# A change to a kernel

A Trainium2 kernel in raw Bass. Each change is traced through the code before it is run; then its result is given, and at the end why.

## The inputs

From the reference program:

~~~python
D_MODEL = 1024
BATCH = 1
SEQ = 256
DEPTH = 2
CHUNK = 64
N_HEADS = 8
N_KV_HEADS = 2
HEAD_DIM = 64
ATTN_WIDTH = N_HEADS * HEAD_DIM
ROPE_DIM = HEAD_DIM // 4
ROPE_THETA = 500000.0
N_IDX_HEADS = 4
IDX_DIM = 64
TOPK_MAX = 256
Q_BLOCK = 128
SGU_CHUNK = 128
SGU_GROUPS = 8
SGU_WIDTH = D_MODEL - ATTN_WIDTH
SGU_GROUP_DIM = SGU_WIDTH // SGU_GROUPS
D_FF = -(-(8 * D_MODEL) // (3 * 256)) * 256
PLE_DIM = 256
ALPHA = (2 * DEPTH) ** 0.25
BETA = (8 * DEPTH) ** -0.25
LN_EPS = 1e-5
Q_COLS = N_HEADS * HEAD_DIM
KV_COLS = N_KV_HEADS * HEAD_DIM
IQ_COLS = N_IDX_HEADS * IDX_DIM
IK_COLS = IDX_DIM
IW_COLS = N_IDX_HEADS
IN_SPLITS = (Q_COLS, KV_COLS, KV_COLS, IQ_COLS, IK_COLS, IW_COLS, SGU_WIDTH, SGU_WIDTH)
IN_COLS = Q_COLS + 2 * KV_COLS + IQ_COLS + IK_COLS + IW_COLS + 2 * SGU_WIDTH
ROPE_THETA_2 = 10000.0
NORM_EPS = 1e-6
NEG_INF = -1e30
D_FF_2 = 4 * D_MODEL
MAX_POS_OFFSET = 4096
MLA_HEADS = 8
MLA_Q_RANK = 384
MLA_KV_RANK = 256
MLA_NOPE = 64
MLA_ROPE = 32
def setup_inputs(seed=0):
    out = dict(first_inputs(seed))
    for name, value in second_inputs(seed + 1).items():
        if name != "x":
            out[name + "_2"] = value
    return out
def setup_inputs(seed=0):
    import zlib
    import numpy as np
    out = dict(_drawn_inputs(seed))
    spreads = {}
    factors = {'sgu_b': 8.0,
     'sgu_ln_g': 8.0,
     'sgu_ln_b': 8.0,
     'norm_mix_2': 3.071,
     'mla_q_lat_norm_2': 8.0,
     'mla_kv_lat_norm_2': 5.66,
     'mla_q_norm_2': 8.0,
     'mla_k_norm_2': 8.0,
     'dil_q_norm_2': 8.0,
     'dil_k_norm_2': 8.0,
     'diff_q_norm_2': 8.0,
     'diff_k_norm_2': 8.0,
     'diff_lambda_2': 8.0,
     'diff_subln_2': 5.016,
     'moba_q_norm_2': 8.0,
     'moba_k_norm_2': 8.0}
    for name, (base, spread) in spreads.items():
        noise = np.random.default_rng([zlib.crc32(name.encode()), seed]).standard_normal(out[name].shape)
        drawn = base * np.exp(spread * noise) if base else spread * noise
        out[name] = __import__('jax').numpy.asarray(drawn.astype(out[name].dtype))
    for name, factor in factors.items():
        out[name] = (out[name] * factor).astype(out[name].dtype)
    return out
~~~

## The kernel

This version passes the check below. Parts that the changes do not touch are left out, as marked.

~~~python
import math
from contextlib import ExitStack
import numpy as np
import concourse.bass as bass
from concourse import mybir
F32 = mybir.dt.float32
BF16 = mybir.dt.bfloat16
I32 = mybir.dt.int32
ALU = mybir.AluOpType
ACT = mybir.ActivationFunctionType
X_ = mybir.AxisListType.X
F32R = mybir.dt.float32r
S, D = 256, 1024
SLOT = 2048
# ... lines 15 to 28 left out
def plan():
    out = []
    def all_rows(name, i, k, *cuts):
        for cols in cuts:
            out.append((name, i, (0, k), cols if isinstance(cols, list) else [cols]))
# ... lines 34 to 49 left out
    for i in range(2):
# ... lines 51 to 64 left out
        for c in range(9):
            if c < 8:
                all_rows("mlp_w1_2", i, 1024, (c * 512, c * 512 + 512))
            if i == 0 and c < 8:
                ada(*ADA[16 + c])
            if c:
# ... lines 71 to 77 stand in the diff
    return sum(b - a for a, b in cols)
def total():
    return sum((r1 - r0) * width(cols) for _, _, (r0, r1), cols in plan())
class Events:
    def __init__(self, semaphore):
        self.semaphore, self.sems, self.value, self.count = semaphore, {}, {}, {}
    def restart(self):
        self.count = {}
    def up(self, kind, *keys):
        return self._signal(kind, keys, 1)
# ... lines 88 to 96 left out
    def at(self, kind, key):
        if (kind, key) not in self.value:
            return self.sems.get(kind), 1
        return self.sems[kind], self.value[kind, key]
# ... lines 101 to 109 left out
    def up(self):
        self.n += 1
        return self.events.up(self.kind, self.n)
    def at(self):
        return self.events.at(self.kind, self.n)
class Waits:
    def __init__(self, eng):
        self.eng, self.past = eng, {}
    def wait_ge(self, sem, value):
        if self.past.get(id(sem), 0) < value:
            self.eng.wait_ge(sem, value)
            self.past[id(sem)] = value
def program(nc, W, xd, xTd, pTd, posd, pos2d, colvd, cstd, cstbd, vecd, sgwd, smalld, out):
    with ExitStack() as ctx:
# ... lines 124 to 127 left out
        with nc.sbuf_tensor("RAW", [128, NBUF, SLOT], F32) as RAW:
            pass
        WB = sb("WB", [128, NBUF, SLOT], F32R)
        X = sb("X", [128, 2, 1024])
        XTH = sb("XTH", [128, 8, 256], F32R)
        XTL = sb("XTL", [128, 8, 256], F32R)
        MIX = sb("MIX", [128, 2, 1024])
        H = sb("H", [128, 2, 3072])
# ... lines 136 to 138 left out
        MV = VEC[:, 2048:3072].rearrange("p (t n) -> p t n", t=2)
# ... lines 140 to 153 left out
        modc = sb("modc", [128, 2, 48])
# ... lines 155 to 165 left out
        banks = [ctx.enter_context(nc.psum_tensor(f"ps{i}", [128, 512], F32)) for i in range(8)]
# ... lines 167 to 186 left out
        def tok(t):
            return slice(t * 128, t * 128 + 128)
# ... lines 189 to 195 left out
        def do(part, *args):
            order.append((part, args))
        free = [(b, []) for b in range(8)]
        def take():
            return free.pop(0)
        def give(b, *events):
            free.append((b, list(events)))
# ... lines 203 to 216 left out
        for n, it in enumerate(seq):
# ... lines 218 to 223 left out
        mod_w = {}
        def uid():
            cur["id"] += 1
            return cur["id"]
# ... lines 228 to 234 left out
        def advance(most=NBUF):
            loads()
            while cur["item"] < cur["load"] and most:
                it = seq[cur["item"]]
                if it["name"] == "ada_w_2":
# ... lines 240 to 244 left out
                    if it["a"]:
                        acc_free[a] = None
                        ada_done.append((a, it["layer"], it["col"] // 512, it["id"], cur["chunk"]))
                        cur["acc"] += 1
                        if cur["acc"] >= 2 and acc_free[cur["acc"] % 2] is None:
# ... lines 250 to 264 left out
        def flush(age=1, most=9):
            while most and ada_done and cur["chunk"] >= ada_done[0][4] + age:
                most -= 1
                a, layer, c, n, _ = ada_done.pop(0)
                f = cur["sum"]
                cur["sum"] += 1
                b, fr = take()
                do("sum", f, a, layer, c, n, b, fr)
                mod_w.setdefault((layer, c // 2), []).append(("mod", f))
                acc_free[a] = [("sum", f)]
                give(b, ("mod", f))
        def chunk_items(name):
            while chunks[cur["chunk"]][0] == "ada_w_2":
                cur["chunk"] += 1
            assert chunks[cur["chunk"]][0] == name, (chunks[cur["chunk"]], name)
# ... lines 280 to 285 stand in the diff
            g = uid()
            ps = [take(), None]
# ... lines 288 to 294 stand in the diff
                assert len(its) <= cur["pairs"]
                advance()
                for t in range(2):
                    if t:
                        while guard is not None and not guard():
                            yield
                        if mid:
                            mid()
                        ps[1] = take()
                    for it in its:
                        slot(it, t)
                        if t and it is its[0]:
                            advance(1)
                        if it is not its[-1]:
                            yield
                    evac(t, ps[t][0], ("mm", (g, t)))
# ... lines 311 to 314 left out
            ps[1] = take()
            for it in its:
# ... lines 317 to 319 left out
                if it is not its[-1]:
                    yield
            for t in range(2):
                evac(t, ps[t][0], ("mm", (g, t)))
            flush()
            yield
        def linear2(name, lhs, after, evacs, mid, pad=(0, 0)):
            ia, ib = chunk_items(name), chunk_items(name)
            assert len(ia) == 2 and len(ib) == 2
            advance()
            ps = [[take(), None], [take(), None]]
            gs = uid(), uid()
            def slot(it, c, t):
# ... lines 333 to 339 stand in the diff
                    ps[0][1], ps[1][1] = take(), take()
                for it in ia:
                    slot(it, 0, t)
                    if t:
                        used(it)
                        if it is ia[0]:
                            advance(1)
                    elif it is ia[0]:
                        mid()
                evacs[0](t, ps[0][t][0], ("mm", (gs[0], t)))
# ... lines 350 to 358 left out
            for t in range(2):
                evacs[1](t, ps[1][t][0], ("mm", (gs[1], t)))
# ... lines 361 to 365 left out
        def partial(name, parts, ps, first, last, evac=None):
            its = []
            for lhs, after in parts:
                its += [(it, lhs, after) for it in chunk_items(name)]
            g = uid()
            def one(n, t):
# ... lines 372 to 378 stand in the diff
                for n in range(len(its)):
                    advance()
                    one(n, 0)
                    one(n, 1)
            else:
                assert len(its) <= cur["pairs"]
                advance()
                for t in range(2):
                    for n in range(len(its)):
# ... lines 388 to 391 left out
            return ("mm", its[-1][0]["id"])
        def alt():
            cur["turn"] += 1
            return "act" if cur["turn"] % 3 else "dve"
        def turn(srcs, after, dst, rows=128, pad=0):
            outs = []
            for a in range(0, len(srcs), 4):
                part = srcs[a:a + 4]
                b, fr = take()
                g, eng = uid(), alt()
                do("turn", g, part, dst(a, len(part)), rows, b, eng, after, fr, 0 if a else pad)
                outs.append(("turn_" + eng, g))
                give(b, outs[-1])
            return outs
        def turn_halves(srcs, after, dh, dl, t, pad=0):
            outs = []
            for a in range(0, len(srcs), 4):
                part = srcs[a:a + 4]
                b, fr = take()
# ... lines 411 to 416 stand in the diff
            return turn_halves([src[:, t, k * 128:k * 128 + 128] for k in range(n)], after, XTH, XTL, t, pad)
        def col(n):
            if cur["col"] + n > 256:
                cur["col"] = 0
            c = cur["col"]
            cur["col"] += n
# ... lines 423 to 437 left out
        def lined(gen, steps):
            for fs in steps:
                if fs is None:
# ... lines 441 to 451 left out
        def attention(units, scale, filler=None, steps=1, pads=(), first=0):
            n = len(units)
            def scores(u, pad):
                u["id"] = uid()
                u["pad"] = pad
                u["scale"] = scale
                u["ps"] = []
                offset = 0
                for segs in u["banks"]:
                    b, fr = take()
# ... lines 462 to 466 left out
                    u["ps"].append((b, fr, cols, segs))
                do("scores", u)
                nseg = sum(len(cols) for _, _, cols, _ in u["ps"])
# ... lines 470 to 504 left out
            for k in range(n + 2):
                if k < n:
                    if "bank" not in units[k]["ok"]:
                        units[k]["ok"]["bank"] = take()
                    scores(units[k], 0 if k else first)
                if 1 <= k <= n:
                    turns(units[k - 1], pads[k - 1] if k <= len(pads) else 2)
                if filler is not None:
                    for _ in range(steps if isinstance(steps, int) else steps[k]):
# ... lines 514 to 520 left out
        def normalised(ok, dst, sums, nh, dv):
            def done():
                g = uid()
                b = ok["bank"][0]
                do("normalise", g, b, dst, sums, col(nh), nh, dv, ok["op"])
                give(b, ("norm", g))
# ... lines 527 to 541 left out
        def ln_tile(key, t, after, between=None):
# ... lines 543 to 549 left out
        hn = [None, None]
        def norm_tile(t, after):
            g = uid()
            ss = col(1)
            do("norm_sq", g, t, ss, after)
            do("rsqrt", ("nt", g), ss, 1.0 / D, 1e-6, ("norm_sq", g))
            do("norm_apply", g, t, ss)
            hn[t] = ("hn", g)
        def norm_mod(layer, k, after):
            assert len(mod_w[(layer, 3 * k)]) == 2 and len(mod_w[(layer, 3 * k + 1)]) == 2
            do("mod_scale", layer, k, mod_w[(layer, 3 * k + 1)])
# ... lines 561 to 573 stand in the diff
        for i in range(2):
            vb = i * 5120
            hw = [[], []]
            def put_in(c, a, b_):
                def put(t, b, done):
                    do("hin", (i, c, t), H[:, t, a:b_], b, b_ - a, done)
                    hw[t].append(("hin", (i, c, t)))
                    give(b, hw[t][-1])
# ... lines 582 to 594 left out
            def gelus():
                for c in range(2):
                    def put(t, b, done, c=c):
                        do("gelu", (i, c, t), t, c, b, [done] + gb_free)
                        gw[t].append(("gelu", (i, c, t)))
                        give(b, gw[t][-1])
# ... lines 601 to 607 left out
            for t in range(2):
                src = ([H[:, t, j * 128:j * 128 + 128] for j in range(4)]
                       + [MIX[:, t, j * 128:j * 128 + 128] for j in range(2)]
                       + [H[:, t, 768 + j * 128:896 + j * 128] for j in range(2)] + [MIX[:, t, 256:384]])
                tw += turn_T(src, [("kd", (i, t, 1)), ("kd", (i, t, 2))] + t_pe, 0, t, pad=0 if t else 4)
            for t in range(2):
                do("sel_start", i, t)
                for par in range(2):
                    b, fr = take()
                    do("sel_score", i, t, par, b, tw, fr, e_free[par], 0 if t or par else 4)
                    give(b, ("sel_relu", (i, t, par)))
# ... lines 619 to 639 left out
            for t in range(2):
# ... lines 641 to 644 left out
                per = 2 // (t + 1)
                for a in range(0, 4, per):
# ... lines 647 to 650 left out
                    outs = [(h * 64, 64, [(n_ * (t + 1) + kb, H[:, kb, 640 + (h // 4) * 64:704 + (h // 4) * 64])
# ... lines 652 to 719 left out
            for c in range(12):
# ... lines 721 to 726 left out
                if c:
                    d = c - 1
                    r2 = 2 * (d % 4)
# ... lines 730 to 798 left out
        def qk_pair(key, x, nh, hd, hf, r0, cos, sin, w, after, sqt, box, out_):
            r = col(nh)
            def first():
# ... lines 802 to 812 left out
        for i in range(2):
# ... lines 814 to 825 left out
            if i == 0:
# ... lines 827 to 881 left out
                gs = [lambda k=k, hf=hf: gain(0, k, hf) for k in range(2) for hf in range(2)]
# ... lines 883 to 899 left out
                for t in range(2):
# ... lines 901 to 904 left out
                    per = 4 // (t + 1)
                    for a in range(0, 8, per):
# ... lines 907 to 909 left out
                        outs = [(h * 64, 64, [(n_ * (t + 1) + kb, MV[:, kb, h * 64:h * 64 + 64])
# ... lines 911 to 925 left out
            else:
# ... lines 927 to 941 left out
                gs = [lambda k=k, hf=hf: gain(1, k, hf) for k in range(2) for hf in range(2)]
# ... lines 943 to 970 left out
                for t in range(2):
# ... lines 972 to 975 left out
                    for a in (0, 2):
# ... lines 977 to 981 left out
                        outs = [(h * 128, 128, [(n_ * (t + 1) + kb, H[:, kb, 1024 + h * 128:1152 + h * 128])
# ... lines 983 to 1004 left out
            for t in range(2):
# ... lines 1006 to 1010 left out
                if i == 0:
                    for h in range(4):
                        order3 = (0, 1, 2) if h % 2 else (0, 2, 1)
                        segs = []
                        for gp in order3:
                            bs, row = (64 * (h % 2), 4 + h // 2) if gp == 2 else (64 * gp, h)
# ... lines 1017 to 1019 left out
                        outs = [(h * 64, 64, [(n_ * (t + 1) + kb, H[:, kb, 1536 + (gp * 4 + h) * 64:1600 + (gp * 4 + h) * 64])
# ... lines 1021 to 1025 left out
                else:
                    per = 2 // (t + 1)
                    for a in range(0, 4, per):
                        hh = [par + 2 * j for par in range(2) for j in range(a, a + per)]
                        segs = [(T[64 * (h % 2):64 * (h % 2) + 64, 8 + h // 2, tok(t)],
                                 T[64 * (h % 2):64 * (h % 2) + 64, 12 + h // 2, 0:nk], nk,
                                 (nk - 128, 128, maskb(B_TRI))) for h in hh]
                        outs = [(h * 64, 64, [(n_ * (t + 1) + kb, H[:, kb, 2560 + h * 64:2624 + h * 64])
                                              for kb in range(t + 1)]) for n_, h in enumerate(hh)]
                        units.append(dict(banks=[segs[0:per], segs[per:]], joint=False, diff=False, same=True, after=tw2,
                                          ok=ok, vafter=dw[5][0] + dw[5][1], sums=[SMd[t][:, h:h + 1] for h in hh],
                                          outs=outs, blocks=[c * 128 for c in range(2 * per * (t + 1))]))
            attention(units, 0.125, fill, first=3 if i else 0)
# ... lines 1039 to 1060 left out
            def put_f(c):
                def put(t, b, done):
                    do("relu2", (i, c, t), t, c, b, done, f_free[c % 2])
                    give(b, ("relu", (i, c, t)))
                return put
            for c in range(9):
# ... lines 1067 to 1073 left out
                if c:
                    d = c - 1
                    los = []
                    for hf in range(2):
                        b, fr = take()
                        g = uid()
                        r2 = 4 * (d % 2) + 2 * hf
                        do("ffn_turn", g, [GB[:, t, (d % 2) * 512 + (hf * 2 + kt) * 128:(d % 2) * 512 + (hf * 2 + kt) * 128 + 128]
                                           for kt in range(2) for t in range(2)], r2, b,
# ... lines 1083 to 1088 stand in the diff
                if c:
                    if acc4 is None:
                        acc4 = [[take(), take()], [take(), take()]]
                    part_ = (4 * (d % 2), los)
                    if d < 7:
                        ht_free[d % 2] = [partial("mlp_w2_2", [part_], acc4, d == 0, False)]
            xg = [[], []]
            if i == 0:
                mod, go = norm_mod(1, 0, [("tp", g), ("sq", (0, 7, 0)), ("sq", (0, 7, 1))])
# ... lines 1098 to 1113 left out
        up, landed, at = events.up, events.landed, events.at
# ... lines 1115 to 1118 left out
        def sync_program(eng):
# ... lines 1120 to 1128 left out
            def store(t, after):
                for e in after:
                    on.wait_ge(*at(*e))
                eng.dma_start(out[0, tok(t), :], X[:, t, :]).then_inc(*landed(f"out{t}", 0))
# ... lines 1133 to 1138 left out
        def gpsimd_program(eng):
# ... lines 1140 to 1147 left out
            def rsqrt(key, x, scale, eps, summed):
                on.wait_ge(*at("cst", 0))
                on.wait_ge(*at(*summed))
                eng.tensor_scalar(x, x, scale, eps, ALU.mult, ALU.add).then_inc(*own.up())
# ... lines 1152 to 1162 left out
            def sgu_ln(i, gw, mean, ss, nb, _):
# ... lines 1164 to 1166 left out
                for t in range(2):
                    on.wait_ge(*at("ln_ss", (i, t)))
                    eng.tensor_scalar(ss[t], ss[t], 1.0 / 512, 1e-5, ALU.mult, ALU.add).then_inc(*own.up())
# ... lines 1170 to 1178 left out
                for t in range(2):
                    x = GB[:, t, 512:1024]
                    on.wait_ge(*at("sgu_g", (i, t)))
                    eng.tensor_tensor(x, x, VEC[:, 2560:3072], ALU.add).then_inc(*up("sgu_ln", (i, t)))
# ... lines 1183 to 1198 left out
        def tensor_program(eng):
# ... lines 1200 to 1205 left out
            def mm(it, t, lhs, outs, first, last, after, fr, pad):
                for e in fr:
                    on.wait_ge(*at(*e))
                busy(outs[0][0], pad)
# ... lines 1210 to 1213 left out
                hi, lo = (WB[:, p, 0:n * w].rearrange("p (k w) -> p k w", k=n) for p in (it["high"], it["raw"]))
                for o, (b, c0, cw, key) in enumerate(outs):
                    for j in range(n):
                        xh, xl = stationary(lhs, it["a"] + j, t)
                        ps = banks[b][:, 0:cw]
                        eng.matmul(ps, xh, hi[:, j, c0:c0 + cw], start=first and j == 0, stop=False)
                        eng.matmul(ps, xh, lo[:, j, c0:c0 + cw], start=False, stop=False)
                        op = eng.matmul(ps, xl, hi[:, j, c0:c0 + cw], start=False, stop=last and j == n - 1)
                    keys = ([key] if key else []) + ([it["id"]] if t and o == len(outs) - 1 else [])
                    if keys:
                        op.then_inc(*up("mm", *keys))
            def total(f, a, layer, c, n, b, after):
# ... lines 1226 to 1233 left out
            def turn(g, srcs, dst, rows, b, by, after, fr, pad):
                for e in fr:
                    on.wait_ge(*at(*e))
                busy(b, pad)
                on.wait_ge(*at("cst", 0))
                for e in after:
                    on.wait_ge(*at(*e))
                for j, src in enumerate(srcs):
                    op = eng.transpose(banks[b][0:rows, j * 128:j * 128 + 128], src, ident)
                op.then_inc(*up("tp", g))
            def halves(g, srcs, dh, dl, b, after, fr, pad):
# ... lines 1245 to 1253 stand in the diff
                    on.wait_ge(*at(*e))
                busy(b, pad)
                for e in after:
                    on.wait_ge(*at(*e))
                for n_, h in enumerate((par, par + 2)):
                    op = eng.matmul(banks[b][:, n_ * nk:n_ * nk + nk], T[64 * par:64 * par + 64, 6 + h // 2, tok(t)],
# ... lines 1260 to 1270 left out
            def gain(g, layer, k, hf, b, after, fr, _):
# ... lines 1272 to 1274 left out
                for j in range(4):
                    c = 24 * k + 16 + hf * 4 + j
                    op = eng.transpose(banks[b][:, j * 128:j * 128 + 128],
                                       modc[:, layer, c:c + 1].to_broadcast([128, 128]), ident)
                op.then_inc(*up("gain_mm", g))
            def scores(u):
                for k, (b, fr, cols, segs) in enumerate(u["ps"]):
# ... lines 1282 to 1288 left out
                for n in range(max(len(segs) for _, _, _, segs in u["ps"])):
                    for b, _, cols, segs in u["ps"]:
# ... lines 1291 to 1293 left out
                for k, (b, _, cols, segs) in enumerate(u["ps"]):
# ... lines 1295 to 1306 left out
            def values(u, b, fr):
# ... lines 1308 to 1313 left out
                for c0, dv, lst in u["outs"]:
# ... lines 1315 to 1318 left out
            parts = dict(mm=mm, sum=total, turn=turn, halves=halves, ffn_turn=ffn_turn, modulate=modulate,
# ... lines 1320 to 1323 left out
        def scalar_program(eng):
            on = Waits(eng)
            def act(dst, src, f, **k):
                return eng.activation(dst, src, f, **k)
            eng.dma_start(GBT, xTd.rearrange("p (k n) -> p k n", k=8)).then_inc(*landed("xT", 0))
            def split(it, after):
# ... lines 1330 to 1333 left out
                act(WB[:, it["high"], 0:w], RAW[:, it["raw"], 0:w], ACT.Copy).then_inc(*up("wh", n))
            def x0(t):
                on.wait_ge(*at("xT", 0))
                act(XTH[:, :, tok(t)], GBT[:, :, tok(t)], ACT.Copy).then_inc(*up("xh0", t))
            def setup():
# ... lines 1339 to 1343 left out
                act(COS[:, :, :], trig[:, 3, :, :], ACT.Sin, bias=cst[:, C_HPI:C_HPI + 1], scale=-1.0
                    ).then_inc(*up("trig", 0))
            def turn(g, srcs, dst, rows, b, by, _, __, ___):
                if by == "act":
                    on.wait_ge(*at("tp", g))
                    act(dst, bank4(b, len(srcs), rows), ACT.Copy).then_inc(*up("turn_act", g))
            def halves(g, srcs, dh, dl, b, _, __, ___):
                on.wait_ge(*at("tp", g))
                act(dh, bank4(b, len(srcs)), ACT.Copy).then_inc(*up("th", g))
            def ffn_turn(g, srcs, r2, b, _, after):
                on.wait_ge(*at("tp", g))
                for e in after:
# ... lines 1356 to 1376 stand in the diff
                    on.wait_ge(*at(*e))
                act(dst, banks[b][:, 0:w], ACT.Copy).then_inc(*up("hin", key))
            def lat(key, dst, b, w, after):
                for e in after:
                    on.wait_ge(*at(*e))
                act(dst, banks[b][:, 0:w], ACT.Copy).then_inc(*up("lat", key))
# ... lines 1383 to 1386 left out
            def sel_score(i, t, par, b, _, __, after, ___):
# ... lines 1388 to 1392 left out
            def sgu_ln(i, gw, mean, ss, nb, after):
                for e in after:
                    on.wait_ge(*at(*e))
                for t in range(2):
# ... lines 1397 to 1400 left out
                    act(SQ[:, 0:512], GB[:, t, 512:1024], ACT.Copy, accum_out=mean[t]).then_inc(*up("ln_sum", (i, t)))
                for t in range(2):
# ... lines 1403 to 1407 left out
                    act(SQ[:, 0:512], GB[:, t, 512:1024], ACT.Square, bias=mean[t], accum_out=ss[t]
                        ).then_inc(*up("ln_ss", (i, t)))
                for t in range(2):
                    on.wait_ge(*at("ln_nb", (i, t)))
                    act(GB[:, t, 512:1024], GB[:, t, 512:1024], ACT.Identity, bias=nb[t], scale=ss[t]
                        ).then_inc(*up("ln_x", (i, t)))
            def p_split(i, after):
# ... lines 1415 to 1417 left out
                act(PTH[:, :, :], PR, ACT.Copy).then_inc(*up("ph", i))
            def soft(u):
# ... lines 1420 to 1424 left out
                for q, (b, _, cols, _) in enumerate(u["ps"]):
                    for c, nk, o in cols:
                        bias = u["nb"][:, 0:1] if u["joint"] else u["nb"][:, k:k + 1]
# ... lines 1428 to 1432 left out
            def ple(key, t, c, b, after):
                for e in after:
                    on.wait_ge(*at(*e))
                act(GB[:, t, c * 512:c * 512 + 512], banks[b][:, :], ACT.Copy).then_inc(*up("ple", key))
            def gate(key, t, c, b, done, _):
                on.wait_ge(*at(*done))
                act(MIX[:, t, c * 512:c * 512 + 512], banks[b][:, :], ACT.Sigmoid).then_inc(*up("gate", key))
# ... lines 1440 to 1453 left out
            def norm_sq(g, t, ss, after):
                for e in after:
                    on.wait_ge(*at(*e))
                act(MIX[:, t, :], X[:, t, :], ACT.Square, accum_out=ss).then_inc(*up("norm_sq", g))
# ... lines 1458 to 1464 left out
            def mla_k(t, b, done, after):
# ... lines 1466 to 1469 left out
                act(k3[:, :, 0:64], banks[b][:, :].rearrange("p (h d) -> p h d", h=8), ACT.Copy).then_inc(*up("mla_k", t))
# ... lines 1471 to 1474 left out
            def gain(g, layer, k, hf, b, _, __, after):
# ... lines 1476 to 1478 left out
                act(VG[:, k, hf * 512:hf * 512 + 512], banks[b][:, :], ACT.Copy).then_inc(*up("gain", g))
            def diff_out(t, b, r, op, after):
                on.wait_ge(*at(*op))
                act(MIX[:, t, 0:512], banks[b][:, :], ACT.Copy).then_inc(*up("diff_cp", t))
# ... lines 1483 to 1485 left out
                act(SCR[:, 0:512], MIX[:, t, 0:512], ACT.Square).then_inc(*up("diff_sq", t))
            parts = dict(split=split, x0=x0, setup=setup, turn=turn, halves=halves, ffn_turn=ffn_turn,
                         modulate=modulate, hin=hin, lat=lat, gelu=gelu, sel_score=sel_score, sgu_ln=sgu_ln,
# ... lines 1489 to 1493 left out
        def vector_program(eng):
            on = Waits(eng)
            own = Own(events, "dve_own")
            def split(it, _):
                n, w = it["id"], it["n"] * it["w"]
                on.wait_ge(*at("wh", n))
                eng.tensor_tensor(WB[:, it["raw"], 0:w], RAW[:, it["raw"], 0:w], WB[:, it["high"], 0:w].bitcast(F32),
                                  ALU.subtract).then_inc(*up("wl", n))
# ... lines 1502 to 1505 left out
            def setup():
# ... lines 1507 to 1525 left out
                eng.tensor_scalar(kk, ang, 1 / (2 * math.pi), MAGIC, ALU.mult, ALU.add).then_inc(*own.up())
                on.wait_ge(*own.at())
                eng.tensor_scalar(kk, kk, -MAGIC, None, ALU.add).then_inc(*own.up())
                on.wait_ge(*own.at())
                eng.scalar_tensor_tensor(out=rr, in0=kk, scalar=-C1, in1=ang, op0=ALU.mult, op1=ALU.add
                                         ).then_inc(*own.up())
                on.wait_ge(*own.at())
                eng.scalar_tensor_tensor(out=ab, in0=kk, scalar=-C2, in1=rr, op0=ALU.mult, op1=ALU.add
                                         ).then_inc(*own.up())
                on.wait_ge(*own.at())
                eng.scalar_tensor_tensor(out=rr, in0=kk, scalar=-C3, in1=ab, op0=ALU.mult, op1=ALU.add
# ... lines 1537 to 1542 left out
            def ada(it, after):
# ... lines 1544 to 1549 left out
                for j in range(4):
                    kt = it["a"] + j
                    if kt == 0:
                        op = eng.tensor_scalar(ACC[:, a, :], view[:, j, :], cond[:, kt:kt + 1], None, ALU.mult)
                    else:
                        on.wait_ge(*at("ada", (n, j - 1) if j else it["prev"]))
                        op = eng.scalar_tensor_tensor(out=ACC[:, a, :], in0=view[:, j, :], scalar=cond[:, kt:kt + 1],
                                                      in1=ACC[:, a, :], op0=ALU.mult, op1=ALU.add)
                    op.then_inc(*up("ada", (n, j)))
            def total(f, a, layer, c, n, b, _):
                on.wait_ge(*at("colv", 0))
                on.wait_ge(*at("sum", f))
                eng.tensor_tensor(modc[:, layer, c * 4:c * 4 + 4], banks[b][:, 0:4],
                                  colv[:, K_ADAB + layer * 48 + c * 4:K_ADAB + layer * 48 + c * 4 + 4], ALU.add
                                  ).then_inc(*up("mod", f))
            def turn(g, srcs, dst, rows, b, by, _, __, ___):
                if by == "dve":
                    on.wait_ge(*at("tp", g))
                    eng.tensor_copy(dst, bank4(b, len(srcs), rows)).then_inc(*up("turn_dve", g))
            def halves(g, srcs, dh, dl, b, _, __, ___):
                on.wait_ge(*at("th", g))
                eng.tensor_tensor(dl, bank4(b, len(srcs)), dh.bitcast(F32), ALU.subtract).then_inc(*up("tl", g))
            def ffn_turn(g, srcs, r2, b, _, __):
                on.wait_ge(*at("th", g))
                eng.tensor_tensor(HTL[:, r2:r2 + 2, :], banks[b][:, :].rearrange("p (n q) -> p n q", n=2),
                                  HTH[:, r2:r2 + 2, :].bitcast(F32), ALU.subtract).then_inc(*up("tl", g))
            def mod_scale(layer, k, scaled):
                scl = modc[:, layer, 24 * k + 8:24 * k + 16]
                for e in scaled:
                    on.wait_ge(*at(*e))
                on.wait_ge(*at("colv", 0))
# ... lines 1581 to 1601 stand in the diff
                n = nh * 2 * hf
                assert n <= 512
                P4 = SCR[:, 0:n].rearrange("p (h a f) -> p h a f", h=nh, a=2)
                Q4 = SCR[:, 512:512 + n].rearrange("p (h a f) -> p h a f", h=nh, a=2)
                eng.tensor_tensor(P4, x4, cb, ALU.mult).then_inc(*own.up())
                eng.tensor_tensor(Q4, x4, sb_, ALU.mult).then_inc(*own.up())
                on.wait_ge(*own.at())
                eng.tensor_tensor(x4[:, :, 0, :], P4[:, :, 0, :], Q4[:, :, 1, :], ALU.subtract)
                return eng.tensor_tensor(x4[:, :, 1, :], P4[:, :, 1, :], Q4[:, :, 0, :], ALU.add)
# ... lines 1611 to 1636 left out
            def sel_score(i, t, par, b, _, __, ___, ____):
# ... lines 1638 to 1640 left out
                for n_, h in enumerate((par, par + 2)):
                    on.wait_ge(*own.at())
                    op = eng.scalar_tensor_tensor(out=SCs[t], in0=E[:, par, n_ * nk:n_ * nk + nk],
                                                  scalar=H[:, t, 1088 + h:1089 + h], in1=SCs[t], op0=ALU.mult, op1=ALU.add)
# ... lines 1645 to 1666 left out
            def p_split(i, _):
                on.wait_ge(*at("ph", i))
                eng.tensor_tensor(PTL[:, :, :], PR, PTH[:, :, :].bitcast(F32), ALU.subtract).then_inc(*up("pl", i))
            def soft(u):
# ... lines 1671 to 1684 left out
                eng.tensor_scalar(u["nb"], mx, -u["scale"], None, ALU.mult).then_inc(*up("nb", u["id"]))
            def joint(u):
                on.wait_ge(*at("exp", (u["id"], len(u["ps"]) - 1)))
                eng.tensor_reduce(u["sums"][0], u["jsums"], X_, ALU.add).then_inc(*own.up())
# ... lines 1689 to 1741 left out
            def ln_apply(key, t, mv):
# ... lines 1743 to 1749 left out
                eng.scalar_tensor_tensor(out=xs, in0=xs, scalar=mv[:, 1:2], in1=VEC[:, 1024:2048], op0=ALU.mult,
                                         op1=ALU.add).then_inc(*up("ln", key))
            def norm_apply(g, t, ss):
                on.wait_ge(*at("rsqrt", ("nt", g)))
                eng.tensor_scalar(MIX[:, t, :], X[:, t, :], ss, None, ALU.mult).then_inc(*up("hn", g))
# ... lines 1755 to 1769 left out
            def add_out(key, t, c, b, after):
# ... lines 1771 to 1773 left out
                eng.tensor_tensor(xs, xs, banks[b][:, :], ALU.add).then_inc(*up("add_out", key))
            def lambdas(lt, after):
# ... lines 1776 to 1782 left out
                eng.tensor_reduce(lt, l2, X_, ALU.add).then_inc(*up("lam_dot", 0))
                on.wait_ge(*at("lam_exp", 0))
                eng.tensor_tensor(lam[:, 0:1], lt[:, 0:1], lt[:, 1:2], ALU.subtract).then_inc(*own.up())
                on.wait_ge(*own.at())
                eng.tensor_scalar(lam[:, 1:2], lam[:, 0:1], LAM, -1.0, ALU.add, ALU.mult).then_inc(*up("lam", 0))
# ... lines 1788 to 1799 left out
            def qk_sq(key, x, sqt, nh, r, _):
                on.wait_ge(*at("qk_sq", key))
                eng.tensor_reduce(r, sqt.rearrange("p (h d) -> p h d", h=nh), X_, ALU.add).then_inc(*up("qk_sum", key))
# ... lines 1803 to 1819 left out
            def gated_put(key, t, c, k, b, after, x_after):
# ... lines 1821 to 1827 left out
                eng.tensor_tensor(xs, xs, ms, ALU.add).then_inc(*up("gx", key))
# ... lines 1829 to 1927 left out
~~~

## The check

Each version is built for the chip and then run in the instruction-level simulator with its race detector on. The run must end, and the outputs must be finite and agree with the reference within bounds. A version can fail by a data race, a semaphore race, a deadlock, NaN or inf, wrong values, a read of memory that it has not written, or a refusal by the build. The simulator fills memory that was never written with NaN and refuses most reads of bytes that still belong to an earlier tile.

## Change 1, to the kernel above

~~~diff
--- before.py
+++ after.py
@@ -71,7 +71,7 @@
                 out.append(("mlp_w2_2", i, (c * 512 - 512, c * 512), [(0, 1024)]))
     return out
 def pieces(k, w):
-    per = SLOT // w
+    per = min(SLOT // w, 4)
     kt = k // 128
     return [(a, min(per, kt - a)) for a in range(0, kt, per)]
 def width(cols):
@@ -280,6 +280,11 @@
             its = [it for it in seq if it["chunk"] == cur["chunk"]]
             cur["chunk"] += 1
             return its
+        blocks_of = {}
+        def wanted(after, lhs, it):
+            lo = it["a"] + (lhs if isinstance(lhs, int) else 0)
+            return [e for e in after
+                    if e not in blocks_of or (blocks_of[e][0] < lo + it["n"] and lo < blocks_of[e][1])]
         def linear(name, lhs, after, evac, touter=False, mid=None, guard=None, pad=(0, 0)):
             its = chunk_items(name)
             w, kts = its[0]["w"], its[-1]["a"] + its[-1]["n"]
@@ -288,7 +293,7 @@
             def slot(it, t):
                 b, fr = ps[t]
                 do("mm", it, t, lhs, [(b, 0, w, (g, t) if it is its[-1] else None)], it is its[0], it is its[-1],
-                   after[t] if it is its[0] else [], fr if it is its[0] else [], pad[t] if it is its[0] else 0)
+                   wanted(after[t], lhs, it), fr if it is its[0] else [], pad[t] if it is its[0] else 0)
                 if t:
                     used(it)
             if touter:
@@ -333,7 +338,7 @@
                 b, fr = ps[c][t]
                 its = (ia, ib)[c]
                 do("mm", it, t, lhs, [(b, 0, it["w"], (gs[c], t) if it is its[-1] else None)], it is its[0],
-                   it is its[-1], after[t] if it is its[0] else [], fr if it is its[0] else [],
+                   it is its[-1], wanted(after[t], lhs, it), fr if it is its[0] else [],
                    pad[t] if it is ia[0] and c == 0 else 0)
             for t in range(2):
                 if t:
@@ -372,7 +377,7 @@
                 it, lhs, after = its[n]
                 end = last and n == len(its) - 1
                 do("mm", it, t, lhs, [(ps[t][c][0], c * 512, 512, (g, t, c) if end else None) for c in range(2)],
-                   first and n == 0, end, after, ps[t][0][1] + ps[t][1][1] if first and n == 0 else [], 0)
+                   first and n == 0, end, wanted(after, lhs, it), ps[t][0][1] + ps[t][1][1] if first and n == 0 else [], 0)
                 if t:
                     used(it)
             if evac is None:
@@ -411,6 +416,7 @@
                 g, n = uid(), len(part)
                 do("halves", g, part, dh[:, a:a + n, tok(t)], dl[:, a:a + n, tok(t)], b, after, fr, 0 if a else pad)
                 outs.append(("tl", g))
+                blocks_of[outs[-1]] = (a, a + n)
                 give(b, outs[-1])
             return outs
         def to_XT(src, n, after, t, pad=0):
@@ -561,13 +567,13 @@
             HM = HMT if k else GBT
             res = [[], []]
             def go(t, pad=0):
-                for a in (0, 4):
-                    b, fr = take()
-                    g = uid()
-                    do("modulate", g, layer, k, t, a, HM, b, fr, [hn[t], ("scale", (layer, k))], mod_w[(layer, 3 * k)], after,
-                       0 if a else pad)
-                    give(b, ("mod_a" if a == 0 else "mod_v", g))
+                gs, bs = (uid(), uid()), (take(), take())
+                do("modulate", gs, layer, k, t, HM, bs, [hn[t], ("scale", (layer, k))], mod_w[(layer, 3 * k)], after, pad)
+                give(bs[0][0], ("mod_a", gs[0]))
+                give(bs[1][0], ("mod_v", gs[1]))
+                for a, g in zip((0, 4), gs):
                     res[t].append(("tl", g))
+                    blocks_of[("tl", g)] = (a, a + 4)
             return res, go
         def turn_T(srcs, after, base, t, rows=128, pad=0):
             return turn(srcs, after, lambda a, c: T[0:rows, base + a:base + a + c, tok(t)], rows, pad)
@@ -1083,6 +1089,7 @@
                            [("sq", (i, d, t)) for t in range(2)] + fr, ht_free[d % 2])
                         give(b, ("tl", g))
                         los.append(("tl", g))
+                        blocks_of[los[-1]] = (r2, r2 + 2)
                     f_free[d % 2] = [("tp", g)]
                 if c < 8:
                     run(gen)
@@ -1245,9 +1252,10 @@
                 turn(g, srcs, None, 128, b, None, after, fr, pad)
             def ffn_turn(g, srcs, r2, b, after, _):
                 turn(g, srcs, None, 128, b, None, after, [], 0)
-            def modulate(g, layer, k, t, a, HM, b, fr, after, _, __, pad):
-                turn(g, [MIX[:, t, (a + j) * 128:(a + j) * 128 + 128] for j in range(4)], None, 128, b, None,
-                     after[:-1], fr, pad)
+            def modulate(gs, layer, k, t, HM, bs, after, _, __, pad):
+                for a, g, (b, fr) in zip((0, 4), gs, bs):
+                    turn(g, [MIX[:, t, (a + j) * 128:(a + j) * 128 + 128] for j in range(4)], None, 128, b, None,
+                         after[:-1], fr, 0 if a else pad)
             def sel_score(i, t, par, b, after, fr, _, pad):
                 nk = 128 * (t + 1)
                 for e in fr:
@@ -1356,21 +1364,19 @@
                     on.wait_ge(*at(*e))
                 act(HTH[:, r2:r2 + 2, :], banks[b][:, :].rearrange("p (n q) -> p n q", n=2), ACT.Copy
                     ).then_inc(*up("th", g))
-            def modulate(g, layer, k, t, a, HM, b, _, after, shifted, also, __):
-                if a == 0:
-                    on.wait_ge(*at("tp", g))
-                    on.wait_ge(*at(*after[-1]))
-                    for e in shifted + also:
-                        on.wait_ge(*at(*e))
-                    for kt in range(4):
-                        op = act(HM[:, kt, tok(t)], banks[b][:, kt * 128:kt * 128 + 128], ACT.Identity,
-                                 bias=modc[:, layer, 24 * k + kt:24 * k + kt + 1],
-                                 scale=modc[:, layer, 24 * k + 8 + kt:24 * k + 9 + kt])
-                    op.then_inc(*up("mod_a", g))
-                    on.wait_ge(*at("mod_a", g))
-                else:
-                    on.wait_ge(*at("mod_v", g))
-                act(XTH[:, a:a + 4, tok(t)], HM[:, a:a + 4, tok(t)], ACT.Copy).then_inc(*up("th", g))
+            def modulate(gs, layer, k, t, HM, bs, after, shifted, also, _):
+                on.wait_ge(*at("tp", gs[0]))
+                on.wait_ge(*at(*after[-1]))
+                for e in shifted + also:
+                    on.wait_ge(*at(*e))
+                for kt in range(4):
+                    op = act(HM[:, kt, tok(t)], banks[bs[0][0]][:, kt * 128:kt * 128 + 128], ACT.Identity,
+                             bias=modc[:, layer, 24 * k + kt:24 * k + kt + 1],
+                             scale=modc[:, layer, 24 * k + 8 + kt:24 * k + 9 + kt])
+                op.then_inc(*up("mod_a", gs[0]))
+                for a, g, made in ((0, gs[0], "mod_a"), (4, gs[1], "mod_v")):
+                    on.wait_ge(*at(made, g))
+                    act(XTH[:, a:a + 4, tok(t)], HM[:, a:a + 4, tok(t)], ACT.Copy).then_inc(*up("th", g))
             def hin(key, dst, b, w, done, after=()):
                 on.wait_ge(*at(*done))
                 for e in after:
@@ -1581,21 +1587,20 @@
                 eng.scalar_tensor_tensor(out=scl, in0=scl, scalar=1.0,
                                          in1=colv[:, K_NRM + layer * 16 + k * 8:K_NRM + layer * 16 + k * 8 + 8],
                                          op0=ALU.add, op1=ALU.mult).then_inc(*up("scale", (layer, k)))
-            def modulate(g, layer, k, t, a, HM, b, _, after, shifted, also, __):
-                if a:
-                    on.wait_ge(*at("tp", g))
-                    on.wait_ge(*at("scale", (layer, k)))
-                    for e in shifted + also:
-                        on.wait_ge(*at(*e))
-                    for j in range(4):
-                        kt = a + j
-                        op = eng.tensor_scalar(HM[:, kt, tok(t)], banks[b][:, j * 128:j * 128 + 128],
-                                               modc[:, layer, 24 * k + 8 + kt:24 * k + 9 + kt],
-                                               modc[:, layer, 24 * k + kt:24 * k + kt + 1], ALU.mult, ALU.add)
-                    op.then_inc(*up("mod_v", g))
-                on.wait_ge(*at("th", g))
-                eng.tensor_tensor(XTL[:, a:a + 4, tok(t)], HM[:, a:a + 4, tok(t)], XTH[:, a:a + 4, tok(t)].bitcast(F32),
-                                  ALU.subtract).then_inc(*up("tl", g))
+            def modulate(gs, layer, k, t, HM, bs, after, shifted, also, _):
+                on.wait_ge(*at("tp", gs[1]))
+                on.wait_ge(*at("scale", (layer, k)))
+                for e in shifted + also:
+                    on.wait_ge(*at(*e))
+                for kt in range(4, 8):
+                    op = eng.tensor_scalar(HM[:, kt, tok(t)], banks[bs[1][0]][:, (kt - 4) * 128:(kt - 3) * 128],
+                                           modc[:, layer, 24 * k + 8 + kt:24 * k + 9 + kt],
+                                           modc[:, layer, 24 * k + kt:24 * k + kt + 1], ALU.mult, ALU.add)
+                op.then_inc(*up("mod_v", gs[1]))
+                for a, g in zip((0, 4), gs):
+                    on.wait_ge(*at("th", g))
+                    eng.tensor_tensor(XTL[:, a:a + 4, tok(t)], HM[:, a:a + 4, tok(t)], XTH[:, a:a + 4, tok(t)].bitcast(F32),
+                                      ALU.subtract).then_inc(*up("tl", g))
             def rope(x4, cos, sin, nh, hf):
                 cb = cos.unsqueeze(1).broadcast_to([128, nh, 2, hf])
                 sb_ = sin.unsqueeze(1).broadcast_to([128, nh, 2, hf])
~~~

### Trace

1. The hunks, in order.
 - `pieces`: `per` is capped at 4. It touches item count, `it["a"]`, `it["n"]`, and WB/RAW slot filling.
 - `blocks_of` and `wanted` are added, as host-side Python only.
 - `linear`, `linear2`: the `after` list goes to every item, filtered, instead of whole to the first item; in `partial` it already went to every item and is now filtered.
 - `turn_halves`, `norm_mod` and the second `ffn_turn` site record block ranges for their `("tl", g)` events.
 - `norm_mod.go`: one `modulate` entry with two group ids and two banks taken together.
 - Tensor, scalar and vector `modulate` are rewritten for that entry. HM, XTH, XTL, two PSUM banks, and the events tp, mod_a, mod_v, th, tl are involved.

2. `pieces`. SLOT is 2048. For w = 512, `SLOT // w` is 4, so nothing moves: k = 1024 gives (0,4),(4,4). For w = 1024 it is 2, again unchanged, and a 512-row `mlp_w2_2` chunk gives (0,2),(2,2). For w = 384 it was 5: (0,5),(5,3) becomes (0,4),(4,4). For w = 256 it was 8: (0,8) becomes (0,4),(4,4). Each piece still fits in 2048 columns, and the pieces still cover kt exactly once. `total()` multiplies rows by width and does not use `pieces`. The offsets of the packed weights and the host packer are in omitted lines.

3. Do assertions on counts break? `linear2` asserts `len(ia) == 2`. A chunk of k = 1024 that passed it had `per` between 4 and 7, which now becomes 4 and still gives two items. `assert len(its) <= cur["pairs"]` in the `touter` path can see two items where a narrow chunk had one. Chunks of 512 columns already have two items in the paths of this kind, such as those of `linear2`, so two is an ordinary load. The value of `pairs` comes from omitted lines. `ada` reads `view[:, j, :]` for j in 0..3 with ACC 512 wide, a four-block item already, so it does not change.

4. Accumulation flags. `mm` uses `start=first and j == 0` and `stop=last and j == n - 1`. With an item split in two, the first piece has first=True, last=False and the second has the reverse. Only the first matmul starts, so the zero region is cleared once. The second piece's j = 0 matmul has start=False and adds. The key is on `its[-1]`, so ("mm",(g,t)) still comes after the last piece. Values are preserved up to fp32 order, and the order of blocks is the same too.

5. `wanted`. `return [e for e in after if e not in blocks_of or (...)]`: unregistered events are always kept. Take XTH after `norm_mod`: registered (0,4) and (4,8). Item a=0,n=4: lo=0, 0<4 and 0<4, so g0 is kept; for g1, 4 < 0+4 is false, so it is dropped. Item a=4: g0 needs 4<4, false; g1 is kept. Blocks 0..3 are read only after tl g0, blocks 4..7 only after tl g1. Is tl enough for XTH as well? The vector engine waits `at("th", g)` before the tl subtraction, so tl carries both halves.

6. `ffn_turn` in the second layer. r2 = 4*(d%2)+2*hf. For d=0: (0,2),(2,4). For d=1: (4,6),(6,8). `part_ = (4 * (d % 2), los)`, so lhs=4 for d=1 and the items a=0,2 give lo=4 and 6, each meeting exactly its event. The bank holds kt-major, t-minor columns, so one event covers both t. The last d=7 has lhs 4 again, and its event ids are new, so no old ids are in `los`. This closes arithmetically.

7. Does a copied list lose late additions? Previously `after[t]` passed the list object itself; `wanted` takes a snapshot. If `go(1)` appended to `res[1]` after the snapshot, its event would be lost. In `linear` with `touter`, `mid()` runs before `ps[1] = take()` and before any t=1 slot. In `linear2`, `mid()` runs in the t=0 pass at `ia[0]`, before t reaches 1. Entries appended after an mm on the in-order tensor queue would come from transposes behind that mm, so a wait on them could not have been met in the passing version either. The snapshot is complete.

8. `turn_halves` registers `(a, a + n)` relative to its `dh`, whereas `wanted` adds an integer lhs. For `to_XT`, dh is XTH from block 0, so the frames agree. Would another caller pass an already offset slice of HTH and consume it with a nonzero integer lhs? Then the event would be dropped and the read would be unordered. The first layer's FFN has `r2 = 2 * (d % 4)`, but its turn call is omitted, as are the latent turns and `stationary`. If that FFN uses `ffn_turn` as the printed layer does, its events are unregistered and always kept. Printed lines show no such mismatch; this remains the main exposure.

9. `go` takes two banks before giving either. With at least two free banks, the allocation is the same as take, give, take, since the give appends at the tail. The pool has 8. At `mid` in `linear2` two banks are held, leaving six; `acc4` holds four and is taken only from c = 1 on. Printed uses do not drain the pool.

10. Argument shapes. `do("modulate", gs, layer, k, t, HM, bs, [..], mod_w, after, pad)` has ten arguments, and each of the three functions takes ten. `bs` is `((b, fr), (b, fr))`: tensor unpacks `(b, fr)`, scalar uses `bs[0][0]`, vector `bs[1][0]`. `after[:-1]` is hn and `after[-1]` is scale. `give(bs[0][0], ("mod_a", gs[0]))` matches the bank's only reader, the four ACT reads; bank 1 is read only by the vector engine before mod_v.

11. Scalar order: tp g0, four activations, mod_a, wait mod_a, th g0, wait mod_v, th g1. That is the former sequence. The self-wait on mod_a remains before HM is re-read.

12. Vector order changes: mod_v is made before tl g0. It waits tp g1, scale, shifted and also. Tensor issues both turns back to back, waiting only for hn and for bank frees from earlier entries. ACT needs mod_v only after th g0. The vector engine then waits th g0, whose producer waits nothing newer than mod_a. No cycle exists. Same-engine read-after-write of HM blocks 4..7: tl g1 reads what mod_v wrote; `at("th", gs[1])` is reached only after ACT waited mod_v, so completion is covered. HM 0..3 comes through mod_a and th g0. tl values still rise g0 then g1, th likewise.

13. Overwriting XTL early? The vector engine waits tp of `gs[1]`, `also` and th of `gs[0]` before it writes XTL 0..3, so XTL 0..3 is as protected as before. `(kt - 4) * 128:(kt - 3) * 128` for kt=4..7 gives 0:128 up to 384:512, inside one bank. Operand forms and memories are unchanged. The Trainium skill's PSUM page makes two engines on one bank and quadrant at once an error; ACT and the vector engine work on different banks here.

14. Later reuse of HTH in the FFN relies on mm of the last item, and that of XTH on a tp behind it. By then every overlapping event has been waited for, since the items cover all blocks. Dropping waits from the first item leaves no gap at the group's end.

15. Weighing. No printed line gives a race, cycle or wrong value. The riskiest new access is the second item's stationary read of XTH/XTL blocks 4..7, closed by `wanted(after[t], lhs, it)` keeping ("tl", gs[1]). What remains is an unseen `turn_halves` caller with an offset destination, which would be a data race, or a pair-count assertion. The forecast is a pass.

Verdict before the run: it passes the check (chance of passing: 75 in 100).

### Result

The version passed the check. It also gave the right result on a Trainium2 chip.

## Why change 1 passed

A near version failed with a data race:

~~~text
PsumBankConflict: PSUM bank conflict (core 0): DVE READ(ps0) and the earlier Activation READ(ps0) both use PSUM bank 0, partitions 0-31, and nothing orders them: the earlier instruction is Activation instruction #308 and engine DVE is only synchronized with Activation instructions through #307.
Prior Instruction I-1562 : ACT Activation wait:S[s_mod]>=2 out=[dt.float32r@XTH_set:[[2048, 128], [1, 128]]] in=[dt.float32@ps0_set:[[512, 128], [1, 128]], dt.float32@modc_set:[[96, 128], [1, 1]], dt.float32@modc_set+8:[[96, 128], [1, 1]], 0] func=ActivationFunctionType.Identity 
[cut]
~~~

From that version to this one (the hunks that bear on the fault; one other is left out):

~~~diff
--- before.py
+++ after.py
@@ -568,10 +568,9 @@
             res = [[], []]
             def go(t, pad=0):
-                for a in (0, 4):
-                    b, fr = take()
-                    g = uid()
-                    do("modulate", g, layer, k, t, a, HM, b, fr, [hn[t], ("scale", (layer, k))], mod_w[(layer, 3 * k)], after,
-                       0 if a else pad)
-                    give(b, ("tl", g))
+                gs, bs = (uid(), uid()), (take(), take())
+                do("modulate", gs, layer, k, t, HM, bs, [hn[t], ("scale", (layer, k))], mod_w[(layer, 3 * k)], after, pad)
+                give(bs[0][0], ("mod_a", gs[0]))
+                give(bs[1][0], ("mod_v", gs[1]))
+                for a, g in zip((0, 4), gs):
                     res[t].append(("tl", g))
                     blocks_of[("tl", g)] = (a, a + 4)
@@ -1365,14 +1365,17 @@
                 act(HTH[:, r2:r2 + 2, :], banks[b][:, :].rearrange("p (n q) -> p n q", n=2), ACT.Copy
                     ).then_inc(*up("th", g))
-            def modulate(g, layer, k, t, a, HM, b, _, after, shifted, also, __):
-                on.wait_ge(*at("tp", g))
-                for e in after[-1:] + shifted:
-                    on.wait_ge(*at(*e))
-                for j in range(4):
-                    kt = a + j
-                    op = act(XTH[:, kt, tok(t)], banks[b][:, j * 128:j * 128 + 128], ACT.Identity,
+            def modulate(gs, layer, k, t, HM, bs, after, shifted, also, _):
+                on.wait_ge(*at("tp", gs[0]))
+                on.wait_ge(*at(*after[-1]))
+                for e in shifted + also:
+                    on.wait_ge(*at(*e))
+                for kt in range(4):
+                    op = act(HM[:, kt, tok(t)], banks[bs[0][0]][:, kt * 128:kt * 128 + 128], ACT.Identity,
                              bias=modc[:, layer, 24 * k + kt:24 * k + kt + 1],
                              scale=modc[:, layer, 24 * k + 8 + kt:24 * k + 9 + kt])
-                op.then_inc(*up("th", g))
+                op.then_inc(*up("mod_a", gs[0]))
+                for a, g, made in ((0, gs[0], "mod_a"), (4, gs[1], "mod_v")):
+                    on.wait_ge(*at(made, g))
+                    act(XTH[:, a:a + 4, tok(t)], HM[:, a:a + 4, tok(t)], ACT.Copy).then_inc(*up("th", g))
             def hin(key, dst, b, w, done, after=()):
                 on.wait_ge(*at(*done))
@@ -1585,19 +1588,18 @@
                                          in1=colv[:, K_NRM + layer * 16 + k * 8:K_NRM + layer * 16 + k * 8 + 8],
                                          op0=ALU.add, op1=ALU.mult).then_inc(*up("scale", (layer, k)))
-            def modulate(g, layer, k, t, a, HM, b, _, after, shifted, also, __):
-                on.wait_ge(*at("tp", g))
+            def modulate(gs, layer, k, t, HM, bs, after, shifted, also, _):
+                on.wait_ge(*at("tp", gs[1]))
                 on.wait_ge(*at("scale", (layer, k)))
                 for e in shifted + also:
                     on.wait_ge(*at(*e))
-                for j in range(4):
-                    kt = a + j
-                    op = eng.tensor_scalar(HM[:, kt, tok(t)], banks[b][:, j * 128:j * 128 + 128],
+                for kt in range(4, 8):
+                    op = eng.tensor_scalar(HM[:, kt, tok(t)], banks[bs[1][0]][:, (kt - 4) * 128:(kt - 3) * 128],
                                            modc[:, layer, 24 * k + 8 + kt:24 * k + 9 + kt],
                                            modc[:, layer, 24 * k + kt:24 * k + kt + 1], ALU.mult, ALU.add)
-                op.then_inc(*own.up())
-                on.wait_ge(*own.at())
-                on.wait_ge(*at("th", g))
-                eng.tensor_tensor(XTL[:, a:a + 4, tok(t)], HM[:, a:a + 4, tok(t)], XTH[:, a:a + 4, tok(t)].bitcast(F32),
-                                  ALU.subtract).then_inc(*up("tl", g))
+                op.then_inc(*up("mod_v", gs[1]))
+                for a, g in zip((0, 4), gs):
+                    on.wait_ge(*at("th", g))
+                    eng.tensor_tensor(XTL[:, a:a + 4, tok(t)], HM[:, a:a + 4, tok(t)], XTH[:, a:a + 4, tok(t)].bitcast(F32),
+                                      ALU.subtract).then_inc(*up("tl", g))
             def rope(x4, cos, sin, nh, hf):
                 cb = cos.unsqueeze(1).broadcast_to([128, nh, 2, hf])
~~~

In this change the riskiest place is `modulate`, where the scalar and vector engines both drain transposed blocks from PSUM. The PSUM page says that two engines on one bank and quadrant at once collide, reads against reads included, and both engines here read all 128 partitions, so only disjoint banks or a semaphore keep it right.

The near version had one bank per group. Its ACT `Identity` read `banks[b]` into XTH while its DVE `tensor_scalar` read the same `banks[b]` into HM. Both waited on `at("tp", g)`, and DVE reached its wait on `at("th", g)` only after its PSUM read. The message shows exactly this: "DVE READ(ps0) and the earlier Activation READ(ps0)", with DVE synchronized only through #307 and the ACT read being #308. That read has output XTH_set and modc_set operands. The DVE instruction is cut from the message, but the `tensor_scalar` is the only DVE read of that bank in the entry, and `give(b, ("tl", g))` keeps any later user of the bank behind `th`.

Here `bs` is `(take(), take())`, both before either `give`, so the banks differ. ACT alone reads `banks[bs[0][0]]` after tp of `gs[0]`; DVE alone reads `banks[bs[1][0]]` after tp of `gs[1]`. Both later steps read HM in SBUF, not PSUM. Each bank is released by its one reader, `("mod_a", gs[0])` and `("mod_v", gs[1])`. The filtered waits also hold: item a=0 keeps the first tl and item a=4 the second, and each tl follows its th.

The trace in hindsight. The forecast was right. Steps 10 and 13 decided it: `bs[0][0]` is ACT's bank, `bs[1][0]` is DVE's, and the release events name the matching readers. Step 5 closes the filtered waits. Recounted, one clause is false: step 12 says that the tensor engine waits only for hn and for bank frees, but `turn` also waits on `at("cst", 0)`. That event does not come from this entry, so the conclusion that no cycle exists stands. Step 13 closes the near version's fault in a sentence and does not say that the two `take()` calls before either `give` make the banks distinct; step 9 has that fact only as an allocation check. Steps 3, 8 and 9 rested partly on left-out lines: the value of `cur["pairs"]`, other callers of `turn_halves`, and the banks held elsewhere. The simulator pass settles these for the checked build: no count assertion fired, no dropped event left a reported race, and the pool did not run dry. The chip run gave the right result.

To carry over. When the draining of PSUM is split between ScalarE and VectorE, list each engine's bank for every read and check that they differ or that a wait orders them, since on trn2 two reads of one bank and quadrant also collide. Check too that each bank's release event comes from its last reader.
